# Two-layer transformer trunk with gated FFNs, differential attention and retention

A Trainium2 kernel in Tile, and a series of changes to it. Each change is traced through the code, then its result is given.

The kernel runs six blocks over 256 tokens: FFN, differential attention, FFN, FFN, retention, FFN. `Weights` streams each weight piece by SP DMA into one of six `raw` slots, copies it to a float32r `hi` on ACT (`round`) and subtracts to form `lo` on DVE (`remain`), with four `hi` and four `lo` slots; the last `remain` of a part frees the raws listed in its `frees` and calls `load` again. `oT` and `mT`, the outputs of attention and retention, are lent slots of the same `raw` tag, and `wts.lent` lowers the number of raws that `load` admits. `Flow` is a model clock that decides in which order the Python code issues tasks and weight work. Tile supplies the data dependencies, and the final `keep_order(tc, 0)` chains every engine's instructions in issue order.

## The inputs

The reference program's inputs, by name, type and shape:

~~~text
x: float32 [1, 256, 1024]
ffn1_norm: float32 [2, 1024]
ffn1_w_in: float32 [2, 1024, 5632]
ffn1_w_out: float32 [2, 2816, 1024]
mix_norm: float32 [2, 1024]
ffn2_norm: float32 [2, 1024]
ffn2_w_in: float32 [2, 1024, 5632]
ffn2_w_out: float32 [2, 2816, 1024]
da_w_in: float32 [1, 1024, 3072]
da_q_gain: float32 [1, 64]
da_k_gain: float32 [1, 64]
da_lambda: float32 [1, 4, 64]
da_subln: float32 [1, 128]
da_w_out: float32 [1, 1024, 1024]
rt_w_in: float32 [1, 1024, 6144]
rt_subln: float32 [1, 4, 512]
rt_w_out: float32 [1, 2048, 1024]
sg_w_in: float32 [0, 1024, 6144]
sg_v_gain: float32 [0, 3072]
sg_w_s: float32 [0, 8, 128, 128]
sg_b_s: float32 [0, 8, 128]
sg_w_out: float32 [0, 3072, 1024]
lr_w_in: float32 [0, 1024, 3072]
lr_conv_w: float32 [0, 4, 1536]
lr_conv_b: float32 [0, 1536]
lr_w_a: float32 [0, 12, 128, 128]
lr_b_a: float32 [0, 1536]
lr_w_x: float32 [0, 12, 128, 128]
lr_b_x: float32 [0, 1536]
lr_lambda: float32 [0, 1536]
lr_w_out: float32 [0, 1536, 1024]
~~~

## The kernel

This version passes the check below.

~~~python
import math
from contextlib import ExitStack
import numpy as np
import concourse.bass as bass
import concourse.tile as tile
from concourse import mybir
from concourse.masks import make_identity
from concourse._compat import with_exitstack
F32 = mybir.dt.float32
F32R = mybir.dt.float32r
BF16 = mybir.dt.bfloat16
AF = mybir.ActivationFunctionType
ALU = mybir.AluOpType
AX = mybir.AxisListType
P = 128
D = 1024
T = 256
NT = T // P
KD = D // P
FF = 2816
EPS = 1e-6
DA_H = 8
DH = 64
RT_H = 4
DV = 512
LAM_INIT = 0.8 - 0.6 * math.exp(0.0)
FAR = 1e30
ROOT_D = 32.0
TAIL = 2
C_DIST = 0
C_DEC = 384
C_END = C_DEC + RT_H * 384
def constants():
    c = np.zeros((P, C_END), np.float32)
    p = np.arange(P)[:, None]
    k = np.arange(T)[None, :]
    for off, n, q0 in ((0, P, 0), (P, T, P)):
        d = (q0 + p) - k[:, :n]
        c[:, C_DIST + off : C_DIST + off + n] = np.where(d >= 0, d, FAR)
    for h in range(RT_H):
        log_g = math.log(1.0 - 2.0 ** (-5.0 - h))
        d = k - p
        dec = np.where(d >= 0, np.exp(np.maximum(d, 0) * log_g), 0.0) / 16.0
        at = C_DEC + h * 384
        c[:, at : at + T] = dec
        c[:, at + T : at + 384] = dec[:, :P]
    return c
class Flow:
    SOON = 300
    def __init__(self):
        self.now, self.tasks, self.n = 0.0, [], 0
        self.urgent, self.idle = 0, lambda: None
        self.free = {"DVE": 0.0, "ACT": 0.0}
    def spawn(self, gen):
        task = {"gen": gen, "due": self.now, "done": False, "n": self.n}
        self.n += 1
        self.tasks.append(task)
        self.step(task)
        return task
    def step(self, task):
        try:
            task["due"] = self.now + next(task["gen"])
        except StopIteration:
            task["done"] = True
            self.tasks.remove(task)
    def tick(self, ns):
        self.now += ns
        while due := [t for t in self.tasks if t["due"] <= self.now]:
            self.step(min(due, key=lambda t: (t["due"], t["n"])))
        if not self.urgent:
            self.idle()
    def wait(self, until):
        while self.now < until:
            self.tick(min(200, until - self.now))
    def join(self, *tasks):
        for task in tasks:
            while not task["done"]:
                self.step(task)
    def charge(self, engine, ns):
        self.free[engine] = max(self.now, self.free[engine]) + ns
    def behind(self, engine, until):
        self.free[engine] = max(self.free[engine], until)
    def soon(self, at, by=0):
        return at <= self.now + self.SOON + by
class Timed:
    def __init__(self, flow, key, engine, fixed, each):
        self.flow, self.key, self.engine, self.fixed, self.each = flow, key, engine, fixed, each
    def __getattr__(self, name):
        issue = getattr(self.engine, name)
        def call(*args, **kw):
            n = max(math.prod(x.shape[1:]) for x in args if hasattr(x, "shape"))
            self.flow.charge(self.key, self.fixed + self.each * n)
            return issue(*args, **kw)
        return call
class Weights:
    RAW, PARTS = 6, 4
    def __init__(self, nc, vec, sca, pool, flow):
        self.nc, self.vec, self.sca, self.pool, self.flow = nc, vec, sca, pool, flow
        self.loads, self.specs = [], []
        self.raws, self.ready, self.parts, self.ends = [], [], [], []
        self.live = self.taken = self.freed = self.lent = 0
        self.landed = 0.0
        self.todo, self.rounded = [], []
        flow.idle = self.paced
    def add(self, src, shape, pieces=1, then=None):
        self.loads.append((src, shape, pieces, then))
        return len(self.loads) - 1
    def part(self, raw, pieces=1, first=None, then=None, frees=None):
        self.specs.append((raw, pieces, first, then, (raw,) if frees is None else frees))
    def cols(self, w, c0, n, k0=0, nk=KD, pieces=1):
        src = w[k0 * P : (k0 + nk) * P, c0 : c0 + n].rearrange("(k p) c -> p k c", p=P)
        self.part(self.add([src], [nk, n], pieces), pieces)
    def pair(self, w, c0, c1, n, k0, nk, pieces=1, then=None):
        src = [
            w[k0 * P : (k0 + nk) * P, c : c + n].rearrange("(k p) c -> p k c", p=P) for c in (c0, c1)
        ]
        return self.add(src, [nk, 2 * n], pieces, then)
    def rows(self, w, k0):
        src = w[k0 * P : (k0 + 2) * P, :].rearrange("(k p) c -> p k c", p=P)
        self.part(self.add([src], [2, w.shape[1]]))
    def seven(self, w, ci, cj, n):
        b22 = self.pair(w, *cj, n, 4, 4)
        b12 = self.pair(w, *cj, n, 0, 4, then=(b22 + 1, b22))
        b11 = self.pair(w, *ci, n, 0, 4)
        b21 = self.pair(w, *ci, n, 4, 4)
        self.part(b11, then=(b11, b12), frees=())
        yield
        self.part(b12, frees=())
        yield
        self.part(b21, frees=())
        yield
        self.part(b11, frees=())
        yield
        self.part(b12, first=(b12, b11, b21, ALU.add), frees=(b12, b21))
        yield
        self.part(b11, first=(b11, b11, b22, ALU.subtract))
        yield
        self.part(b22)
        yield
    def load(self, most=1000):
        while len(self.raws) < min(len(self.loads), most) and self.live < self.RAW - self.lent:
            i = len(self.raws)
            parts, shape, pieces, then = self.loads[i]
            raw = self.pool.tile([P] + shape, F32, tag="raw", name=f"raw{i}", bufs=self.RAW)
            n = shape[0] // pieces
            c = shape[-1] // len(parts)
            for k in range(0, shape[0], n):
                for j, part in enumerate(parts):
                    self.nc.sync.dma_start(
                        raw[:, k : k + n, j * c : (j + 1) * c], part[:, k : k + n, :]
                    )
            self.landed = max(self.landed, self.flow.now + 2000) + 1.5 * math.prod(shape)
            self.raws.append(raw)
            self.ready.append(self.landed)
            self.live += 1
            if then:
                self.dma_sum(*then)
    def dma_sum(self, to, by):
        self.nc.gpsimd.dma_start(self.raws[to], self.raws[by], accum_op=ALU.add)
        self.ready[to] = max(self.ready[to], self.ready[by], self.flow.now) + 9000
    def reserve(self, n=1):
        self.lent += n
    def lend(self, name, dtype, shape):
        return self.pool.tile([P] + shape, dtype, tag="raw", name=name, bufs=self.RAW)
    def give_back(self):
        self.lent -= 1
    def haste(self):
        return 2000 * max(0, 3 - (len(self.parts) - len(self.rounded) - self.taken))
    def can_round(self, forced=False):
        if self.todo:
            return True
        i = len(self.parts)
        if i >= min(len(self.specs), self.freed + self.PARTS):
            return False
        self.load()
        raw, _, first, _, _ = self.specs[i]
        need = [raw] if first is None else [raw, *first[1:3]]
        if max(need) >= len(self.raws):
            return False
        return forced or (
            all(self.flow.soon(self.ready[n]) for n in need)
            and (first is None or self.flow.soon(self.flow.free["DVE"], self.haste()))
        )
    def round(self):
        flow = self.flow
        if not self.todo:
            i = len(self.parts)
            raw, pieces, first, _, _ = self.specs[i]
            if first is not None:
                to, a, b, op = first
                flow.behind("DVE", max(self.ready[a], self.ready[b]))
                self.vec.tensor_tensor(self.raws[to], self.raws[a], self.raws[b], op)
                self.ready[to] = flow.free["DVE"]
            shape = self.loads[raw][1]
            hi = self.pool.tile([P] + shape, F32R, tag="hi", name=f"hi{i}", bufs=self.PARTS)
            lo = self.pool.tile([P] + shape, F32R, tag="lo", name=f"lo{i}", bufs=self.PARTS)
            n = shape[0] // pieces
            self.todo = [(i, slice(k, k + n)) for k in range(0, shape[0], n)]
            self.parts.append((hi, lo))
            self.ends.append(0)
        i, ks = self.todo.pop(0)
        raw = self.specs[i][0]
        flow.behind("ACT", self.ready[raw])
        self.sca.copy(self.parts[i][0][:, ks, :], self.raws[raw][:, ks, :])
        self.rounded.append((i, ks, not self.todo, flow.free["ACT"]))
    def remain(self):
        i, ks, last, end = self.rounded.pop(0)
        hi, lo = self.parts[i]
        raw, _, _, then, frees = self.specs[i]
        self.flow.behind("DVE", end)
        self.vec.tensor_tensor(
            lo[:, ks, :], self.raws[raw][:, ks, :], hi[:, ks, :], ALU.subtract
        )
        if last:
            self.ends[i] = self.flow.free["DVE"]
            if then:
                self.ready[then[0]] = max(self.ready[then[0]], self.ends[i])
                self.dma_sum(*then)
            for raw in frees:
                self.raws[raw] = None
                self.live -= 1
            self.load()
    def paced(self):
        flow = self.flow
        while True:
            by = self.haste()
            if self.rounded and flow.soon(self.rounded[0][3]) and flow.soon(flow.free["DVE"], by):
                self.remain()
            elif len(self.rounded) < 2 and flow.soon(flow.free["ACT"], by) and self.can_round():
                self.round()
            else:
                return
    def take(self):
        i = self.taken
        while len(self.ends) <= i or not self.ends[i]:
            if len(self.parts) > i and not (self.todo and self.todo[0][0] == i):
                self.remain()
            else:
                assert self.can_round(True)
                self.round()
        self.taken += 1
        self.flow.wait(self.ends[i] - 400)
        return self.parts[i]
    def free(self, n=1):
        self.freed += n
def issued(tc):
    return tc.nc.cur_bb.bb.instructions
def keep_order(tc, start, *engines):
    before = {}
    dep = mybir.DependencyInfo(mybir.DependencyClass.NoSync, mybir.DependencyReason.DATA)
    for ins in issued(tc)[start:]:
        if engines and ins.engine not in engines:
            continue
        if ins.engine in before:
            tc.add_manual_dep(ins, before[ins.engine], dep, reason="order")
        before[ins.engine] = ins.name
@with_exitstack
def trunk_kernel(ctx: ExitStack, tc: tile.TileContext, io, out: bass.AP):
    nc = tc.nc
    const = ctx.enter_context(tc.tile_pool(name="const", bufs=1))
    wpool = ctx.enter_context(tc.tile_pool(name="wpool", bufs=4))
    act = ctx.enter_context(tc.tile_pool(name="act", bufs=1))
    blkp = ctx.enter_context(tc.tile_pool(name="blkp", bufs=9))
    work = ctx.enter_context(tc.tile_pool(name="work", bufs=2))
    small = ctx.enter_context(tc.tile_pool(name="small", bufs=4))
    psum = ctx.enter_context(tc.tile_pool(name="psum", bufs=8, space=bass.MemoryType.PSUM))
    flow = Flow()
    vec = Timed(flow, "DVE", nc.vector, 160, 1.04)
    sca = Timed(flow, "ACT", nc.scalar, 190, 0.85)
    wts = Weights(nc, vec, sca, wpool, flow)
    def bank(name):
        return psum.tile([P, 512], F32, tag="ps", name=name)
    def blk(name, dtype, shape):
        return blkp.tile([P] + shape, dtype, tag="blk", name=name)
    h = [act.tile([P, D], F32, tag=f"h{t}", name=f"h{t}") for t in range(NT)]
    def load_x(t):
        for n in range(2):
            ns = slice(n * 512, (n + 1) * 512)
            nc.sync.dma_start(h[t][:, ns], io["x"][0, t * P : (t + 1) * P, ns])
    g_row = blk("g_row", F32, [D])[0:1, :]
    nc.sync.dma_start(g_row, io["ffn1_norm"][0:1, :])
    load_x(0)
    ident = const.tile([P, P], F32, name="ident")
    make_identity(nc, ident)
    half = const.tile([P, 8], F32, name="half")
    vec.memset(half, -0.5)
    ones = const.tile([1, P], F32, name="ones")
    vec.memset(ones, 1.0)
    PAIRS = {"a": (2, 3), "b": (5, 6), "c": (8, 9)}
    ITEMS = (
        "u0 u1 a a o0 a a o1 a u4 a o2 a b b o3 b b o4 b u7 b o5 b c c o6 c c o7 c c u10 c o8"
    ).split()
    def plan_ffn(w_in, w_out):
        first = not wts.specs
        cols = lambda j: (j * 256, FF + j * 256)
        pairs = {p: wts.seven(w_in, cols(i), cols(j), 256) for p, (i, j) in PAIRS.items()}
        for item in ITEMS:
            if item in pairs:
                next(pairs[item])
                continue
            j = int(item[1:])
            if item[0] == "u":
                for i in range(2):
                    pieces = (4, 2)[i] if first and j == 0 else 1
                    wts.part(wts.pair(w_in, *cols(j), 256, 4 * i, 4, pieces), pieces)
            else:
                wts.rows(w_out, 2 * j)
        for c in range(FF // 256 - TAIL, FF // 256):
            wts.rows(w_out, 2 * c)
    def plan_tokens(w, c0):
        for i in range(2):
            wts.cols(w, c0, 512, 4 * i, 4)
    plan_ffn(io["ffn1_w_in"][0], io["ffn1_w_out"][0])
    w = io["da_w_in"][0]
    for c0 in (0, D, 512, D + 512, 2 * D, 2 * D + 512):
        plan_tokens(w, c0)
    for c in range(KD // 2):
        wts.rows(io["da_w_out"][0], 2 * c)
    plan_ffn(io["ffn2_w_in"][0], io["ffn2_w_out"][0])
    plan_ffn(io["ffn1_w_in"][1], io["ffn1_w_out"][1])
    w = io["rt_w_in"][0]
    for hd in range(RT_H):
        plan_tokens(w, 2 * D + hd * DV)
        wts.cols(w, hd * 256, 256)
        wts.cols(w, D + hd * 256, 256)
        plan_tokens(w, 2 * D + RT_H * DV + hd * DV)
    for c in range(RT_H * DV // 256):
        wts.rows(io["rt_w_out"][0], 2 * c)
    plan_ffn(io["ffn2_w_in"][1], io["ffn2_w_out"][1])
    def mm(ps, lhsT, rhs, start, stop, more=False):
        nc.tensor.matmul(ps, lhsT=lhsT, rhs=rhs, start=start, stop=stop, skip_group_check=more)
        flow.tick(7 + rhs.free_size() / 2.4 if lhsT.dtype == F32R else 7 + rhs.free_size() / 0.6)
    xn = [None]
    def mm_tokens(ps, t, part, k0, nk, first, last):
        hi, lo = part
        for k in range(nk):
            xh = xn[0][:, k0 + k, t * P : (t + 1) * P]
            xl = xn[0][:, k0 + k, T + t * P : T + (t + 1) * P]
            mm(ps, xh, hi[:, k, :], first and k == 0, False)
            mm(ps, xl, hi[:, k, :], False, False)
            mm(ps, xh, lo[:, k, :], False, last and k == nk - 1)
    def mm_product(ps, left, part, more=False):
        hi, lo = part
        for k in range(KD // 2):
            lh, ll = left(k)
            mm(ps, lh, hi[:, k, :], k == 0 and not more, False, more)
            mm(ps, ll, hi[:, k, :], False, False, more)
            mm(ps, lh, lo[:, k, :], False, k == KD // 2 - 1, more)
        wts.free()
    def mm_cols(ps, part, c):
        hi, lo = part
        cs = slice(c * P, (c + 1) * P)
        for k in range(KD):
            both = [
                (ps, hi[:, k, cs], xn[0][:, k, :], k == 0, k == KD - 1),
                (ps[:, :T], lo[:, k, cs], xn[0][:, k, :T], False, False),
            ]
            for args in reversed(both) if k == KD - 1 else both:
                mm(*args)
    def transposes(name, src, n):
        pt = bank(name)
        for j in range(n):
            nc.tensor.transpose(pt[:, j * P : (j + 1) * P], src[:, j * P : (j + 1) * P], ident)
        flow.now += 115 * n
        return pt
    def proj_tokens(each, before=(None, None)):
        ws = [wts.take() for _ in range(2)]
        for t in range(NT):
            if before[t] is not None:
                flow.join(before[t])
            ps = bank(f"pj{flow.n}_{t}")
            for i, part in enumerate(ws):
                mm_tokens(ps, t, part, 4 * i, 4, i == 0, i == 1)
                if t == NT - 1:
                    wts.free()
            each(t, ps)
    def split_to(hi, lo, src):
        sca.copy(hi, src)
        flow.behind("DVE", flow.free["ACT"])
        vec.tensor_tensor(lo, src, hi, ALU.subtract)
    def sum_halves(out_ap, ps, name):
        rest = work.tile([P, T], F32, tag="hh", name=f"rest_{name}", bufs=4)
        sca.copy(rest, ps[:, T:])
        flow.behind("DVE", flow.free["ACT"])
        vec.tensor_tensor(out_ap, ps[:, :T], rest, ALU.add)
    def load_gain(src, scale=1.0, n=D, tag="gain"):
        g = work.tile([P, n], F32, tag=tag, name=f"g{flow.n}_{src.tensor.name}", bufs=1)
        nc.sync.dma_start(g, src.partition_broadcast(P))
        if scale != 1.0:
            vec.tensor_scalar_mul(g, g, scale)
        return g
    ssp = {}
    def square_half(t, n, name):
        if n == 0:
            ssp[t] = small.tile([P, 2], F32, tag=f"ssp{t}", name=f"ssp_{name}{t}", bufs=2)
        junk = work.tile([P, 512], BF16, tag="junk", name=f"junk_{name}{t}{n}", bufs=1)
        sca.activation(
            junk,
            h[t][:, n * 512 : (n + 1) * 512],
            AF.Square,
            scale=1.0 / ROOT_D,
            accum_out=ssp[t][:, n : n + 1],
        )
    def inv_rms(ss_ap, n, name):
        r = small.tile([P, n], F32, tag=f"r{n}", name=f"r_{name}")
        nc.gpsimd.tensor_tensor(r, ss_ap, half[:, :n], ALU.pow)
        return r
    def new_xn(name):
        return act.tile([P, KD, 2 * T], F32R, tag="xn", name=f"xn_{name}")
    xs = {}
    def norm_transpose(t, dst, gain, name, sums=None):
        v = small.tile([P, 1], F32, tag="ssv", name=f"v_{name}{t}")
        vec.tensor_scalar(v, ssp[t][:, 0:1], ssp[t][:, 1:2], EPS, ALU.add, ALU.add)
        r = inv_rms(v, 1, f"{name}{t}")
        x = xs[t] = blk(f"xs_{name}{t}", F32, [2, 512])
        for n in range(2):
            sl = slice(n * 512, (n + 1) * 512)
            vec.scalar_tensor_tensor(x[:, n, :], h[t][:, sl], r, gain[n], ALU.mult, ALU.mult)
        yield 3200
        for n in range(2):
            pt = transposes(f"pt_{name}{t}{n}", x[:, n, :], 4)
            split_to(
                dst[:, n * 4 : n * 4 + 4, t * P : (t + 1) * P],
                dst[:, n * 4 : n * 4 + 4, T + t * P : T + (t + 1) * P],
                pt.rearrange("p (k c) -> p k c", c=P),
            )
            if n == 0:
                yield 600
        if t == NT - 1:
            flow.urgent -= 1
            if sums is not None:
                sums.append(flow.spawn(sums_transpose(sums, name)))
    def sums_transpose(sums, name):
        x0, x1 = xs[0], xs[1]
        yield 500
        ab = blk(f"ab_{name}", F32, [2, 512])
        cd = blk(f"cd_{name}", F32, [2, 512])
        vec.tensor_tensor(ab[:, 0, :], x1[:, 1, :], x1[:, 0, :], ALU.subtract)
        vec.scalar_tensor_tensor(
            ab[:, 1, :], ab[:, 0, :], -1.0, x0[:, 0, :], ALU.mult, ALU.subtract
        )
        vec.tensor_tensor(cd[:, 0, :], x0[:, 0, :], x1[:, 0, :], ALU.subtract)
        vec.scalar_tensor_tensor(
            cd[:, 1, :], x0[:, 1, :], -1.0, ab[:, 1, :], ALU.mult, ALU.subtract
        )
        for i, src in ((2, cd), (1, ab), (0, ab), (3, cd)):
            yield max(1000, flow.free["DVE"] - flow.now + 500)
            pt = transposes(f"ps_{name}{i}", src[:, i % 2, :], 4)
            s = blk(f"sum_{name}{i}", F32R, [2, 4, P])
            split_to(s[:, 0], s[:, 1], pt.rearrange("p (k c) -> p k c", c=P))
            sums[i] = s
    class OutProj:
        def __init__(self, nk, src, coef, name, gain, last=False, sums=None):
            self.nk, self.src, self.coef, self.name = nk, src, coef, name
            self.gain, self.last, self.sums = gain, last, sums
            self.ys = None
        def mms(self, t, c0, n, c, part):
            hi, lo = part
            y = self.ys[t, c0 // 512][:, c0 % 512 : c0 % 512 + n]
            for k in range(2):
                kk = 2 * c + k
                ah, al = self.src(kk)
                ah, al = ah[:, t * P : (t + 1) * P], al[:, t * P : (t + 1) * P]
                cs = slice(c0, c0 + n)
                more = self.last and (t, c0 // 512) == (NT - 1, 1)
                mm(y, ah, hi[:, k, cs], kk == 0, False, more)
                mm(y, al, hi[:, k, cs], False, False, more)
                mm(y, ah, lo[:, k, cs], False, kk == self.nk - 1, more)
        def chunk(self, c):
            if self.ys is None:
                self.ys = {
                    (t, i): bank(f"y_{self.name}{t}{i}") for t in range(NT) for i in range(2)
                }
            part = wts.take()
            for t in range(NT):
                for i in range(2):
                    self.mms(t, i * 512, 512, c, part)
            wts.free()
        def finish(self):
            name, last = self.name, self.last
            pieces = [[(0, 512), (512, 512)] for _ in range(NT)]
            if last:
                pieces[-1][1:] = [(512, 256), (768, 256)]
            tails = [wts.take() for _ in range(TAIL)]
            tasks = []
            if not last:
                xn[0] = new_xn(name)
            for t in range(NT):
                for c0, n in pieces[t]:
                    if not last and (t, c0) == (0, 512):
                        flow.urgent += 1
                    for i, part in enumerate(tails):
                        self.mms(t, c0, n, self.nk // 2 - TAIL + i, part)
                        if t == NT - 1 and c0 + n == D:
                            wts.free()
                    cs = slice(c0, c0 + n)
                    y = self.ys[t, c0 // 512][:, c0 % 512 : c0 % 512 + n]
                    vec.scalar_tensor_tensor(
                        h[t][:, cs], y, self.coef, h[t][:, cs], ALU.mult, ALU.add
                    )
                    if last:
                        nc.sync.dma_start(out[0, t * P : (t + 1) * P, cs], h[t][:, cs])
                    else:
                        square_half(t, c0 // 512, name)
                if not last:
                    halves = [self.gain[:, :512], self.gain[:, 512:]]
                    tasks.append(
                        flow.spawn(norm_transpose(t, xn[0], halves, name, self.sums))
                    )
            return tasks
    def out_proj(nk, src, coef, name, gain, sums=None):
        y = OutProj(nk, src, coef, name, gain, sums=sums)
        for c in range(nk // 2 - TAIL):
            y.chunk(c)
        return y.finish()
    def new_sums():
        return [None] * 4
    def ffn(name, before, sums, next_gain, next_sums=None, last=False):
        hT, done, ends = {}, {}, {}
        def gate(tag, src, sign=1.0):
            s = work.tile([P, 256], F32, tag="s", name=f"s_{tag}")
            sca.activation(s, src[:, :256], AF.Silu, scale=sign)
            flow.behind("DVE", flow.free["ACT"])
            g = work.tile([P, 256], F32, tag="hh", name=f"g_{tag}", bufs=4)
            if sign == 1.0:
                vec.tensor_tensor(g, src[:, 256:], s, ALU.mult)
            else:
                vec.scalar_tensor_tensor(g, src[:, 256:], sign, s, ALU.mult, ALU.mult)
            return g, flow.free["DVE"]
        def finish_unit(j, gs):
            yield max(g[1] for g in gs) - flow.now + 500
            pt = bank(f"ptg_{name}{j}")
            for i in range(2):
                for t in range(NT):
                    at = (2 * i + t) * P
                    nc.tensor.transpose(
                        pt[:, at : at + P], gs[t][0][:, i * P : (i + 1) * P], ident
                    )
            flow.now += 300
            hT[j] = blk(f"hT_{name}{j}", F32R, [2, 2, T])
            split_to(hT[j][:, :, 0, :], hT[j][:, :, 1, :], pt.rearrange("p (i c) -> p i c", c=T))
            ends[j] = flow.free["DVE"]
        def unit(j):
            ws, gs = [], []
            for t in range(NT):
                if j == 0:
                    flow.join(before[t])
                if t == 0:
                    ws = [wts.take() for _ in range(2)]
                ps = bank(f"ps_{name}{j}{t}")
                for i, part in enumerate(ws):
                    mm_tokens(ps, t, part, 4 * i, 4, i == 0, i == 1)
                    if t == NT - 1:
                        wts.free()
                gs.append(gate(f"{name}{j}{t}", ps))
                if name == "f0" and j == t == 0:
                    keep_order(tc, opening)
            done[j] = flow.spawn(finish_unit(j, gs))
        def units(i, j):
            yield
            flow.join(sums[-1])
            tag = f"{name}{i}"
            def x(t, k0):
                ts, tl = slice(t * P, (t + 1) * P), slice(T + t * P, T + (t + 1) * P)
                return lambda k: (xn[0][:, k0 + k, ts], xn[0][:, k0 + k, tl])
            def s(n):
                return lambda k: (sums[n][:, 0, k, :], sums[n][:, 1, k, :])
            def out_of(what, ps):
                to = work.tile([P, 512], F32, tag="xs", name=f"{what}_{tag}", bufs=3)
                sca.copy(to, ps)
                return to, flow.free["ACT"]
            b1 = bank(f"b1_{tag}")
            mm_product(b1, x(0, 0), wts.take())
            p1, copied = out_of("p1", b1)
            yield
            b3 = bank(f"b3_{tag}")
            mm_product(b3, s(2), wts.take())
            p7, seven = out_of("p7", b3)
            yield
            b2 = bank(f"b2_{tag}")
            mm_product(b2, x(0, 4), wts.take())
            flow.behind("DVE", copied)
            vec.tensor_tensor(p1, b2, p1, ALU.add)
            g11 = gate(f"{tag}_11", p1)
            yield
            flow.wait(copied)
            mm_product(b1, s(1), wts.take(), True)
            u2, copied = out_of("u2", b1)
            yield
            flow.wait(seven)
            mm_product(b3, x(1, 4), wts.take(), True)
            flow.behind("DVE", copied)
            vec.tensor_tensor(u2, b3, u2, ALU.add)
            g21 = gate(f"{tag}_21", u2)
            done[i] = flow.spawn(finish_unit(i, (g11, g21)))
            yield
            flow.wait(copied)
            mm_product(b1, s(0), wts.take(), True)
            vec.scalar_tensor_tensor(p7, b1, -1.0, p7, ALU.mult, ALU.subtract)
            summed = flow.free["DVE"]
            g22 = gate(f"{tag}_22", p7)
            yield
            flow.wait(summed)
            mm_product(b1, s(3), wts.take(), True)
            g12 = gate(f"{tag}_12", b1, -1.0)
            done[j] = flow.spawn(finish_unit(j, (g12, g22)))
            yield
        def src(k):
            flow.join(done[k // 2])
            flow.wait(ends[k // 2])
            return hT[k // 2][:, k % 2, 0, :], hT[k // 2][:, k % 2, 1, :]
        y = OutProj(FF // P, src, 0.5, f"{name}o", next_gain, last, next_sums)
        pairs = {p: units(*ij) for p, ij in PAIRS.items()}
        for p in pairs.values():
            next(p)
        for item in ITEMS:
            if item in pairs:
                next(pairs[item])
            else:
                {"u": unit, "o": y.chunk}[item[0]](int(item[1:]))
        return y.finish()
    def attention(before, next_gain, next_sums):
        dist = const.tile([P, 384], F32, name="dist")
        nc.sync.dma_start(dist, io["consts"][:, C_DIST : C_DIST + 384])
        gq = const.tile([P, 1], F32, name="gq")
        gk = const.tile([P, 1], F32, name="gk")
        go = const.tile([P, 1], F32, name="go")
        for m in range(2):
            ms = slice(m * DH, (m + 1) * DH)
            nc.sync.dma_start(gq[ms, :], io["da_q_gain"].rearrange("a d -> d a"))
            nc.sync.dma_start(gk[ms, :], io["da_k_gain"].rearrange("a d -> d a"))
        nc.sync.dma_start(go, io["da_subln"].rearrange("a d -> d a"))
        vec.tensor_scalar_mul(gk, gk, math.sqrt(DH))
        vec.tensor_scalar_mul(go, go, math.sqrt(2 * DH) * (1.0 - LAM_INIT))
        lam = work.tile([P, 4, DH], F32, tag="a", name="lam")
        nc.sync.dma_start(lam, io["da_lambda"][0].partition_broadcast(P))
        lp = const.tile([P, 2, DH], F32, name="lp")
        vec.tensor_tensor(lp, lam[:, 0::2, :], lam[:, 1::2, :], ALU.mult)
        ls = const.tile([P, 2], F32, name="ls")
        vec.tensor_reduce(ls, lp, AX.X, ALU.add)
        le = const.tile([P, 2], F32, name="le")
        sca.activation(le, ls, AF.Exp)
        nlam = const.tile([P, 1], F32, name="nlam")
        vec.tensor_scalar(nlam, le[:, 1:2], le[:, 0:1], LAM_INIT, ALU.subtract, ALU.subtract)
        def grouped_norm(ps, ng, dim, name, w0, w1):
            sq = work.tile([P, 512], F32, tag="xs", name=f"sq_{name}", bufs=3)
            sca.activation(sq, ps, AF.Square)
            ss = small.tile([P, ng], F32, tag=f"ss{ng}", name=f"ss_{name}")
            vec.tensor_reduce(ss, sq.rearrange("p (g d) -> p g d", d=dim), AX.X, ALU.add)
            vec.tensor_scalar_add(ss, ss, dim * EPS)
            r = inv_rms(ss, ng, name)
            yield w0
            qn = work.tile([P, 512], F32, tag="xs", name=f"qn_{name}", bufs=3)
            vec.tensor_tensor(
                qn.rearrange("p (g d) -> p g d", d=dim),
                ps.rearrange("p (g d) -> p g d", d=dim),
                r.unsqueeze(2).broadcast_to([P, ng, dim]),
                ALU.mult,
            )
            yield w1
            return transposes(f"ptn_{name}", qn, 4).rearrange("p (j c) -> p j c", c=P)
        def heads_norm(t, ps, dst, gcol, name):
            pt = yield from grouped_norm(ps, 8, DH, name, 4000, 7000)
            sca.activation(dst[:, :, t * P : (t + 1) * P], pt, AF.Identity, scale=gcol)
        def proj_heads(gcol, name, before=(None, None)):
            dst = blk(f"T_{name}", F32, [4, T])
            tasks = []
            proj_tokens(
                lambda t, ps: tasks.append(
                    flow.spawn(heads_norm(t, ps, dst, gcol, f"{name}{t}"))
                ),
                before,
            )
            return dst, tasks
        sides = (slice(0, P), slice(P, 384))
        def head(g, hh, qT, kT, need, wait, res):
            yield wait
            flow.join(*need)
            slope = 2.0 ** (-8.0 * (g * 4 + hh + 1) / DA_H)
            z = small.tile([P, 4], F32, tag="z", name=f"z_{g}{hh}")
            ps_ = []
            for m in range(2):
                name = f"{g}{hh}{m}"
                ms = slice(m * DH, (m + 1) * DH)
                ps = bank(f"s_{name}")
                nc.tensor.matmul(
                    ps[:, 0:P], lhsT=qT[ms, hh, 0:P], rhs=kT[ms, hh, 0:P], start=True, stop=True
                )
                nc.tensor.matmul(
                    ps[:, P:384], lhsT=qT[ms, hh, P:T], rhs=kT[ms, hh, :], start=True, stop=True
                )
                flow.now += 650
                sb = work.tile([P, 384], F32, tag="a", name=f"sb_{name}")
                vec.scalar_tensor_tensor(sb, dist, -slope, ps[:, :384], ALU.mult, ALU.add)
                nm = small.tile([P, 2], F32, tag="nm", name=f"nm_{name}")
                p = work.tile([P, 384], F32, tag="sb"[m], name=f"p_{name}")
                for t, cs in enumerate(sides):
                    vec.tensor_reduce(nm[:, t : t + 1], sb[:, cs], AX.X, ALU.max, negate=True)
                    sca.activation(
                        p[:, cs],
                        sb[:, cs],
                        AF.Exp,
                        bias=nm[:, t : t + 1],
                        accum_out=z[:, 2 * m + t : 2 * m + t + 1],
                    )
                ps_.append(p)
            yield (2500, 5000)[g]
            rz = small.tile([P, 4], F32, tag="rz", name=f"rz_{g}{hh}")
            vec.reciprocal(rz, z)
            vec.tensor_scalar(rz[:, 2:4], rz[:, 2:4], nlam, None, ALU.mult)
            a = work.tile([P, 384], F32, tag="att", name=f"att_{g}{hh}")
            for t, cs in enumerate(sides):
                vec.tensor_scalar(
                    ps_[1][:, cs], ps_[1][:, cs], rz[:, 2 + t : 3 + t], None, ALU.mult
                )
                vec.scalar_tensor_tensor(
                    a[:, cs], ps_[0][:, cs], rz[:, t : t + 1], ps_[1][:, cs], ALU.mult, ALU.add
                )
            yield (6500, 5500)[g]
            pt = transposes(f"pa_{g}{hh}", a, 3)
            if hh % 2 == 0:
                res[g, hh // 2] = blk(f"aT_{g}{hh}", F32, [2, 384])
            sca.copy(res[g, hh // 2][:, hh % 2, :], pt[:, :384])
        aTs, oT = {}, {}
        def values(g, v, need, outs):
            po = [bank(f"po_{g}{t}") for t in range(NT)]
            for hh in range(4):
                flow.join(need[hh])
                if hh == 0:
                    yield (800, 5000)[g]
                aT = aTs[g, hh // 2][:, hh % 2, :]
                hs = slice(hh * P, (hh + 1) * P)
                for t, cs, vt, first, last in (
                    (0, slice(0, P), 0, True, True),
                    (1, slice(P, T), 0, True, False),
                    (1, slice(T, 384), 1, False, True),
                ):
                    nc.tensor.matmul(
                        po[t][:, hs], lhsT=aT[:, cs], rhs=v[:, vt, hs], start=first, stop=last
                    )
                flow.now += 670
                yield 0
            norms = [flow.spawn(values_norm(g, t, po[t], outs)) for t in range(NT)]
            yield 0
            flow.join(*norms)
        def values_norm(g, t, po, outs):
            wait = (2500, (3500, 4500)[t])[g]
            pt = yield from grouped_norm(po, 4, 2 * DH, f"o{g}{t}", 3500, wait)
            hi = outs[:, :, 0, t * P : (t + 1) * P]
            lo = outs[:, :, 1, t * P : (t + 1) * P]
            sca.activation(hi, pt, AF.Identity, scale=go)
            flow.behind("DVE", flow.free["ACT"])
            vec.scalar_tensor_tensor(lo, pt, go, hi, ALU.mult, ALU.subtract)
        heads = {}
        wts.reserve(2)
        for g in range(2):
            qT, tq = proj_heads(gq, f"q{g}", before if g == 0 else (None, None))
            kT, tk = proj_heads(gk, f"k{g}")
            waits = [(11000, 12000)[g] + 4000 * hh for hh in range(4)]
            heads[g] = [
                flow.spawn(head(g, hh, qT, kT, tq + tk, wait, aTs)) for hh, wait in enumerate(waits)
            ]
        tv = []
        for g in range(2):
            v = blk(f"v_{g}", F32, [NT, 512])
            proj_tokens(lambda t, ps, v=v: sca.copy(v[:, t, :], ps))
            oT[g] = wts.lend(f"oT_{g}", F32R, [4, 2, T])
            tv.append(flow.spawn(values(g, v, heads[g], oT[g])))
        def src(k):
            flow.join(tv[k // 4])
            if k == 4 and wts.lent == 2:
                wts.give_back()
            return oT[k // 4][:, k % 4, 0, :], oT[k // 4][:, k % 4, 1, :]
        ready = out_proj(KD, src, 1.0, "dao", next_gain, next_sums)
        wts.give_back()
        return ready
    def retention(before, next_gain, next_sums):
        mT, done = [], []
        def mix(hd, v, qk, sg, sub, dec, pair):
            yield 4000
            sT = bank(f"sT_{hd}")
            for cs, ks, qs in (
                (slice(0, T), slice(0, P), slice(0, T)),
                (slice(T, 384), slice(P, T), slice(P, T)),
            ):
                for dk in range(2):
                    nc.tensor.matmul(
                        sT[:, cs],
                        lhsT=qk[:, 2 + dk, ks],
                        rhs=qk[:, dk, qs],
                        start=dk == 0,
                        stop=dk == 1,
                    )
            flow.now += 1300
            pT = work.tile([P, 384], F32, tag="att", name=f"pT_{hd}")
            vec.tensor_tensor(pT, sT[:, :384], dec, ALU.mult)
            ph = work.tile([P, 384], F32R, tag="s", name=f"ph_{hd}")
            pl = work.tile([P, 384], F32R, tag="b", name=f"pl_{hd}")
            split_to(ph, pl, pT)
            yield 3500
            po = [bank(f"rpo_{hd}{t}") for t in range(NT)]
            for t, cs, vt, first, last in (
                (0, slice(0, P), 0, True, True),
                (1, slice(P, T), 0, True, False),
                (1, slice(T, 384), 1, False, True),
            ):
                for lhs, rhs in ((ph, 0), (ph, 1), (pl, 0)):
                    nc.tensor.matmul(
                        po[t],
                        lhsT=lhs[:, cs],
                        rhs=v[rhs][:, vt, :],
                        start=first and lhs is ph and rhs == 0,
                        stop=last and lhs is pl,
                    )
            flow.now += 2000
            rs = []
            for t in range(NT):
                junk = work.tile([P, 512], BF16, tag="junk", name=f"rj_{hd}{t}", bufs=1)
                ss = small.tile([P, 1], F32, tag="ssr", name=f"ssr_{hd}{t}")
                sca.activation(junk, po[t], AF.Square, accum_out=ss)
                vec.tensor_scalar_add(ss, ss, DV * EPS)
                rs.append(inv_rms(ss, 1, f"rt{hd}{t}"))
            yield from gated(hd, po, rs, sg, pair)
        def gated(hd, po, rs, sg, pair):
            while len(gates[hd]) < NT:
                yield 1000
            ms = []
            for t in range(NT):
                m = work.tile([P, 512], F32, tag="xs", name=f"m_{hd}{t}", bufs=3)
                vec.scalar_tensor_tensor(m, po[t], rs[t], sg[:, t, :], ALU.mult, ALU.mult)
                ms.append(m)
            yield 4500
            for t in range(NT):
                pt = transposes(f"ptm_{hd}{t}", ms[t], 4).rearrange("p (j c) -> p j c", c=P)
                split_to(
                    pair[:, :, 0, t * P : (t + 1) * P], pair[:, :, 1, t * P : (t + 1) * P], pt
                )
                yield 0
        gates = {}
        wts.reserve(1)
        for hd in range(RT_H):
            if hd > 0:
                wts.reserve(1)
            dec = work.tile([P, 384], F32, tag="dec", name=f"dec_{hd}", bufs=1)
            nc.sync.dma_start(dec, io["consts"][:, C_DEC + hd * 384 : C_DEC + (hd + 1) * 384])
            sub = load_gain(io["rt_subln"][0, hd], math.sqrt(DV), DV, "sub")
            v = [blk(f"rv_{hd}{i}", F32R, [NT, DV]) for i in range(2)]
            proj_tokens(
                lambda t, ps: split_to(v[0][:, t, :], v[1][:, t, :], ps),
                before if hd == 0 else (None, None),
            )
            qk = blk(f"rqk_{hd}", F32, [4, T])
            for i in range(2):
                part = wts.take()
                for c in range(2):
                    ps = bank(f"pqk_{hd}{i}{c}")
                    mm_cols(ps, part, c)
                    if c == 1:
                        wts.free()
                    sum_halves(qk[:, 2 * i + c, :], ps, f"qk{hd}{i}{c}")
            sg = blk(f"sg_{hd}", F32, [NT, DV])
            pair = wts.lend(f"mT_{hd}", F32R, [4, 2, T])
            mT.append(pair)
            gates[hd] = []
            done.append(flow.spawn(mix(hd, v, qk, sg, sub, dec, pair)))
            def gate(t, ps):
                sca.activation(sg[:, t, :], ps, AF.Silu)
                vec.tensor_tensor(sg[:, t, :], sg[:, t, :], sub, ALU.mult)
                gates[hd].append(t)
            proj_tokens(gate)
        def src(k):
            flow.join(done[k // 4])
            if RT_H - wts.lent < k // 4:
                wts.give_back()
            return mT[k // 4][:, k % 4, 0, :], mT[k // 4][:, k % 4, 1, :]
        ready = out_proj(RT_H * DV // P, src, 1.0, "rto", next_gain, next_sums)
        wts.give_back()
        return ready
    wts.load(1)
    load_x(1)
    wts.load()
    warm = bank("warm")
    for _ in range(3):
        nc.tensor.transpose(warm[:, :P], ident, ident)
    g0 = [bank(f"g0{n}") for n in range(2)]
    for n in range(2):
        nc.tensor.matmul(
            g0[n], lhsT=ones, rhs=g_row[:, n * 512 : (n + 1) * 512], start=True, stop=True
        )
    for _ in range(3):
        nc.tensor.transpose(warm[:, :P], ident, ident)
    xn[0] = new_xn("in")
    flow.urgent += 1
    ready = []
    opening = len(issued(tc))
    for n in range(2):
        square_half(0, n, "in")
    sums = new_sums()
    ready.append(flow.spawn(norm_transpose(0, xn[0], g0, "in")))
    for _ in range(4):
        wts.round()
    for _ in range(2):
        wts.remain()
    flow.join(ready[0])
    for _ in range(2):
        wts.remain()
    for n in range(2):
        square_half(1, n, "in")
    for _ in range(4):
        wts.round()
    wts.remain()
    ready.append(flow.spawn(norm_transpose(1, xn[0], g0, "in", sums)))
    for _ in range(3):
        wts.remain()
    ready = ffn("f0", ready, sums, load_gain(io["mix_norm"][0]))
    sums = new_sums()
    ready = attention(ready, load_gain(io["ffn2_norm"][0]), sums)
    then = new_sums()
    ready = ffn("f1", ready, sums, load_gain(io["ffn1_norm"][1]), then)
    ready = ffn("f2", ready, then, load_gain(io["mix_norm"][1]))
    sums = new_sums()
    ready = retention(ready, load_gain(io["ffn2_norm"][1]), sums)
    ffn("f3", ready, sums, None, last=True)
    keep_order(tc, 0)
    assert wts.freed == len(wts.specs) and not flow.tasks
_INS = [
    "x", "ffn1_norm", "ffn1_w_in", "ffn1_w_out", "mix_norm", "ffn2_norm", "ffn2_w_in", "ffn2_w_out",
    "da_w_in", "da_q_gain", "da_k_gain", "da_lambda", "da_subln", "da_w_out",
    "rt_w_in", "rt_subln", "rt_w_out",
]
def kernel(**inputs):
    import concourse.bacc as _bacc
    from concourse.bass_utils import run_bass_kernel_spmd as _run
    nc = _bacc.Bacc("TRN2", target_bir_lowering=False, num_devices=1)
    arrays, io = {}, {}
    given = {n: np.ascontiguousarray(inputs[n]) for n in _INS} | {"consts": constants()}
    for name, a in given.items():
        arrays[f"in_{name}_dram"] = a
        io[name] = nc.dram_tensor(
            f"in_{name}_dram", a.shape, mybir.dt.from_np(a.dtype), kind="ExternalInput"
        ).ap()
    out = nc.dram_tensor("out_0_dram", (1, T, D), F32, kind="ExternalOutput").ap()
    with tile.TileContext(nc) as tc:
        trunk_kernel(tc, io, out)
    r = _run(nc, [arrays], core_ids=[0])
    return r.results[0]["out_0_dram"]
~~~

## The check

Each version is built for the chip and then run in the instruction-level simulator with its race detector on. The run must end, and the outputs must be finite and agree with the reference within bounds. A version can fail by a data race (a PSUM bank conflict among them), a semaphore race, a deadlock, NaN or inf, wrong values, a read of memory that it has not written, or a refusal by the build. The simulator fills memory that was never written with NaN and refuses most reads of bytes that still belong to an earlier tile. Tile gives a tile its slot at its first write; tiles of one tag take their slots in the order in which the code first writes them, while other ready work may be reordered; a deadlock over slots is found when the kernel is built.

## Change 1, to the kernel above

~~~diff
--- before.py
+++ after.py
@@ -752,7 +752,6 @@
             flow.behind("DVE", flow.free["ACT"])
             vec.scalar_tensor_tensor(lo, pt, go, hi, ALU.mult, ALU.subtract)
         heads = {}
-        wts.reserve(2)
         for g in range(2):
             qT, tq = proj_heads(gq, f"q{g}", before if g == 0 else (None, None))
             kT, tk = proj_heads(gk, f"k{g}")
@@ -837,10 +836,7 @@
                 )
                 yield 0
         gates = {}
-        wts.reserve(1)
         for hd in range(RT_H):
-            if hd > 0:
-                wts.reserve(1)
             dec = work.tile([P, 384], F32, tag="dec", name=f"dec_{hd}", bufs=1)
             nc.sync.dma_start(dec, io["consts"][:, C_DEC + hd * 384 : C_DEC + (hd + 1) * 384])
             sub = load_gain(io["rt_subln"][0, hd], math.sqrt(DV), DV, "sub")
@@ -921,7 +917,7 @@
     sums = new_sums()
     ready = retention(ready, load_gain(io["ffn2_norm"][1]), sums)
     ffn("f3", ready, sums, None, last=True)
-    keep_order(tc, 0)
+    keep_order(tc, 0, mybir.EngineType.SP, mybir.EngineType.PE)
     assert wts.freed == len(wts.specs) and not flow.tasks
 _INS = [
     "x", "ffn1_norm", "ffn1_w_in", "ffn1_w_out", "mix_norm", "ffn2_norm", "ffn2_w_in", "ffn2_w_out",
~~~

The change removes every `wts.reserve` call while keeping `lend` and `give_back`, and limits the final `keep_order` to the SP and PE queues. Two things are to be checked: whether each `oT` and `mT` tile can get a `raw` slot without waiting on work ordered behind it on SP or PE, and whether the `raw` loads admitted once `wts.lent` is negative can all get slots.

While `wts.lent` is 0, each `remain` that lowers `self.live` calls `self.load()` at once, so six unreleased raws precede every `oT` first write in tag order. A release needs a `round` copy on ACT and a subtraction on DVE, both unchained, and the `hi` and `lo` slots of the part four earlier. For `oT[0]` that part is a value projection's, which reads `xn`. `oT[1]` is written within chunk 0, behind `oT[0]` and six raws, and needs two releases, so the parts four earlier are chunk 1's or earlier, and chunks 0 and 1 read `oT[0]`. No SP or PE instruction that waits for the tile is needed.

Both conditional `give_back` tests stay false, so the closing calls make `wts.lent` -1, then -2, and `load` admits seven, then eight raws. A surplus DMA holds SP until the next part that frees a raw is subtracted. Parts go in fixed order and fit six slots, so the loads needed up to that part precede the surplus. Projections reading `xn` release raws for `mT[0]` to `mT[2]`. `mT[3]` is first read at `k` = 12, after six chunks that free those three tiles and all eight `rt_w_out` raws.

Verdict: it passes the check.

Result: the version passed the check.

## Change 2, on top of change 1

~~~diff
--- before.py
+++ after.py
@@ -917,7 +917,7 @@
     sums = new_sums()
     ready = retention(ready, load_gain(io["ffn2_norm"][1]), sums)
     ffn("f3", ready, sums, None, last=True)
-    keep_order(tc, 0, mybir.EngineType.SP, mybir.EngineType.PE)
+    keep_order(tc, 0, mybir.EngineType.SP, mybir.EngineType.DVE)
     assert wts.freed == len(wts.specs) and not flow.tasks
 _INS = [
     "x", "ffn1_norm", "ffn1_w_in", "ffn1_w_out", "mix_norm", "ffn2_norm", "ffn2_w_in", "ffn2_w_out",
~~~

The change makes the final `keep_order` chain the SP and DVE queues instead of SP and PE, with the `wts.reserve` calls still absent. Two things are to be checked: whether the `remain` subtractions that release `raw` slots for `oT` and `mT` come ahead, in DVE order, of instructions needing those tiles, and whether SP loads admitted under a negative `wts.lent` wait only on releases that can happen.

`wts.lent` is 0 in `attention` until its closing `give_back`, so `load` refills to six live raws, and each `remain` that lowers `self.live` calls `self.load()` itself. When `values_norm` issues `sca.activation(hi, pt, AF.Identity, scale=go)`, the first write of `oT[0]`, six raws stand ahead of it in tag order and none of their releasing subtractions has been issued. The next DVE instruction is `vec.scalar_tensor_tensor(lo, pt, go, hi, ALU.mult, ALU.subtract)`, with no `tick` between the two.

The DVE chain therefore puts every later `remain` behind that `lo`. The activation waits for one of six `raw` slots. Each of these six, held by a raw, is freed only by a `remain` subtraction. That subtraction is behind `lo`, and `lo` reads the `hi` that the activation has not written. ACT is unchained, so `round` copies can run ahead until the four `hi` slots are full, but a copy alone frees no raw.

No `give_back` has run by then, so `wts.lent` is not yet negative. The surplus SP loads belong to later blocks, and the circle closes before them.

Verdict: it deadlocks.

Result: the version deadlocked.

~~~text
DeadlockException: Deadlock detected!
Tile hi56_2386 (needed by I-2388, InstTensorCopy from kernel.py::93) is waiting for a slot of tag 'hi' of pool 'wpool' (bufs=4); all of that tag's slots are held by hi52_2043, hi53_2073, hi54_2135, hi55_2262.
Tile oT_0_2160 (needed by I-2243, InstActivation from kernel.py::93) is waiting for a slot of tag 'raw' of pool 'wpool' (bufs=6); all of that tag's slots are held by raw46_1764, raw47_1821, raw48_1910, raw49_2081, raw50_2117, raw51_2147.
If the tiles on a line above must be live at the same time, raise bufs= for their tag or give some of them another tag.
  line 939, in kernel: with tile.TileContext(nc) as tc:
~~~

## Change 3, to the kernel above

~~~diff
--- before.py
+++ after.py
@@ -752,7 +752,6 @@
             flow.behind("DVE", flow.free["ACT"])
             vec.scalar_tensor_tensor(lo, pt, go, hi, ALU.mult, ALU.subtract)
         heads = {}
-        wts.reserve(2)
         for g in range(2):
             qT, tq = proj_heads(gq, f"q{g}", before if g == 0 else (None, None))
             kT, tk = proj_heads(gk, f"k{g}")
~~~

The change deletes `wts.reserve(2)` from `attention`, leaving its `lend` and `give_back` calls, the reservations in `retention` and the ordering of every engine. Two things are to be checked: whether `oT` can get a `raw` slot from releases that precede its first write in each engine's order, and whether the count in `wts.lent` that reaches `retention` still leaves a slot for each `mT` tile.

With no reservation `wts.lent` is 0 in `attention`, and each `remain` that lowers `self.live` calls `self.load()` at once, which brings it back to six. The first write of `oT[0]` is `sca.activation(hi, pt, AF.Identity, scale=go)` in `values_norm`. Six raws precede it in tag order, and every subtraction that would release one is issued after it. The DVE instruction issued directly after the activation is the `lo` one, which reads `hi`.

`keep_order(tc, 0)` chains DVE, so those subtractions stand behind `lo`. The activation waits for a `raw` slot, all six slots wait for subtractions, the subtractions wait for `lo`, and `lo` waits for the activation. No step can go first.

The test `k == 4 and wts.lent == 2` is false, so the closing `give_back` leaves -1. The four reservations in `retention` then count 0, 1, 2, 3, one fewer than the `mT` tiles in use. This second miscount lies later in every chain than `oT[0]`, so the build deadlocks on `oT[0]` first.

Verdict: it deadlocks.

Result: the version deadlocked.

~~~text
DeadlockException: Deadlock detected!
Tile oT_0_2160 (needed by I-2243, InstActivation from kernel.py::93) is waiting for a slot of tag 'raw' of pool 'wpool' (bufs=6); all of that tag's slots are held by raw46_1764, raw47_1821, raw48_1910, raw49_2081, raw50_2117, raw51_2147.
If the tiles on a line above must be live at the same time, raise bufs= for their tag or give some of them another tag.
  line 942, in kernel: with tile.TileContext(nc) as tc:
~~~

## Change 4, on top of change 1

~~~diff
--- before.py
+++ after.py
@@ -158,9 +158,8 @@
     def dma_sum(self, to, by):
         self.nc.gpsimd.dma_start(self.raws[to], self.raws[by], accum_op=ALU.add)
         self.ready[to] = max(self.ready[to], self.ready[by], self.flow.now) + 9000
-    def reserve(self, n=1):
-        self.lent += n
     def lend(self, name, dtype, shape):
+        self.lent += 1
         return self.pool.tile([P] + shape, dtype, tag="raw", name=name, bufs=self.RAW)
     def give_back(self):
         self.lent -= 1
@@ -917,7 +916,7 @@
     sums = new_sums()
     ready = retention(ready, load_gain(io["ffn2_norm"][1]), sums)
     ffn("f3", ready, sums, None, last=True)
-    keep_order(tc, 0, mybir.EngineType.SP, mybir.EngineType.PE)
+    keep_order(tc, 0, mybir.EngineType.SP)
     assert wts.freed == len(wts.specs) and not flow.tasks
 _INS = [
     "x", "ffn1_norm", "ffn1_w_in", "ffn1_w_out", "mix_norm", "ffn2_norm", "ffn2_w_in", "ffn2_w_out",
~~~

The change drops `reserve`, makes `lend` increment `wts.lent` itself, and limits the final `keep_order` to the SP queue. Two things are to be checked: whether `oT` and `mT` can get `raw` slots when `load` has already filled them before `lend` is called, and whether the `give_back` conditions in both `src` functions keep `wts.lent` equal to the number of lent tiles still in use.

At the first `lend` six raws are loaded and `wts.lent` becomes 1, so `load` admits nothing until `self.live` is below 5. `oT[0]` needs one release. `oT[1]`, with `wts.lent` at 2, needs two at most. The releasing copies and subtractions are issued later, but only SP is chained, so ACT and DVE may run them first. They need `hi` and `lo` slots of parts four earlier: value projections reading `xn`, or chunks 0 and 1 reading `oT[0]`. For each `mT` they need projections reading `xn` or chunks reading an earlier `mT`. None depends on the waiting tile, and the raws concerned are loaded ahead of it on SP.

In `attention` the count reaches 2. `k == 4` first occurs in `finish`, after chunks 0 and 1 issued all reads of `oT[0]`, and gives 1; the closing call gives 0. In `retention` it reaches 4. `RT_H - wts.lent < k // 4` holds as 0 < 1, 1 < 2 and 2 < 3 at `k` = 4, 8 and 12, each after the previous tile's reads, and the closing call gives 0.

Verdict: it passes the check.

Result: the version passed the check.

## Change 5, on top of change 4

~~~diff
--- before.py
+++ after.py
@@ -916,7 +916,7 @@
     sums = new_sums()
     ready = retention(ready, load_gain(io["ffn2_norm"][1]), sums)
     ffn("f3", ready, sums, None, last=True)
-    keep_order(tc, 0, mybir.EngineType.SP)
+    keep_order(tc, 0, mybir.EngineType.SP, mybir.EngineType.Activation)
     assert wts.freed == len(wts.specs) and not flow.tasks
 _INS = [
     "x", "ffn1_norm", "ffn1_w_in", "ffn1_w_out", "mix_norm", "ffn2_norm", "ffn2_w_in", "ffn2_w_out",
~~~

The change adds the Activation queue to the final `keep_order`, which so far chained SP alone, while `lend` still increments `wts.lent` when called. Two things are to be checked: whether the first Activation write to each `oT` and `mT` tile waits only on `raw` releases whose `round` copies precede it in that queue, and whether SP loads ordered after those tiles' first writes can still proceed.

The first `lend` follows the first value projection, with six raws loaded and `freed` at 42 + 10 = 52. The first `da_w_out` part was already copied and subtracted; the second has only now become eligible for `round`. `tick` runs all due tasks before `self.idle()`. `head(1, 0)` is due 12000 ns after the key projection, and the value projection took 48 × 220 ns plus 1.27 µs of transposes, so the next `tick` reaches it. Its two `flow.now += 650` pass the 800 of `values`. The `yield 0` steps and `flow.join(*norms)` then issue the first activation into `oT[0]` inside that same `tick`, ahead of the second part's copy.

On the ACT chain the activation waits for one of six `raw` slots. The next release is that part's subtraction, which reads the `hi` its copy writes, and the copy stands behind the activation.

A later SP load follows `oT[0]` in tag order and frees no slot. The `Exp` activations behind the stuck write stop too, so the score tiles of tag `a` stay held.

Verdict: it deadlocks.

Result: the version deadlocked.

~~~text
DeadlockException: Deadlock detected!
Tile oT_0_2160 (needed by I-2243, InstActivation from kernel.py::93) is waiting for a slot of tag 'raw' of pool 'wpool' (bufs=6); all of that tag's slots are held by raw46_1764, raw47_1821, raw48_1910, raw49_2081, raw50_2117, raw51_2147.
Tile sb_130_2327 (needed by I-2328, InstTensorScalarPtr from kernel.py::93) is waiting for a slot of tag 'a' of pool 'work' (bufs=2); all of that tag's slots are held by sb_120_2278, sb_121_2289.
If the tiles on a line above must be live at the same time, raise bufs= for their tag or give some of them another tag.
  line 938, in kernel: with tile.TileContext(nc) as tc:
~~~

## Change 6, to the kernel above

~~~diff
--- before.py
+++ after.py
@@ -752,7 +752,6 @@
             flow.behind("DVE", flow.free["ACT"])
             vec.scalar_tensor_tensor(lo, pt, go, hi, ALU.mult, ALU.subtract)
         heads = {}
-        wts.reserve(2)
         for g in range(2):
             qT, tq = proj_heads(gq, f"q{g}", before if g == 0 else (None, None))
             kT, tk = proj_heads(gk, f"k{g}")
@@ -921,7 +920,7 @@
     sums = new_sums()
     ready = retention(ready, load_gain(io["ffn2_norm"][1]), sums)
     ffn("f3", ready, sums, None, last=True)
-    keep_order(tc, 0)
+    keep_order(tc, 0, mybir.EngineType.SP)
     assert wts.freed == len(wts.specs) and not flow.tasks
 _INS = [
     "x", "ffn1_norm", "ffn1_w_in", "ffn1_w_out", "mix_norm", "ffn2_norm", "ffn2_w_in", "ffn2_w_out",
~~~

The change deletes `wts.reserve(2)` from `attention`, keeps the reservations in `retention`, and limits the final `keep_order` to the SP queue. Two things are to be checked: whether the `raw` slots that `oT` needs are released by work that does not depend on `oT` or on later SP loads, and whether `wts.lent` on entry to `retention` leaves every `mT` tile a slot it can obtain.

In `attention` `wts.lent` is 0 and `load` keeps six raws live, so each `oT` first write waits for a release issued after it. That release is a copy on ACT and a subtraction on DVE, neither chained, on a raw whose SP load is already ahead. Its `hi` and `lo` slots come from the part four earlier. For `oT[0]` that is a value projection's, reading `xn`; for `oT[1]`, written within chunk 0 behind `oT[0]` and six raws, two releases are needed, and the parts four earlier are chunk 1's or earlier; chunks 0 and 1 read `oT[0]`. The waiting tile feeds none of these.

The closing `give_back` leaves -1, so `load` admits seven raws until `retention`. The seventh DMA holds SP until the next part that frees a raw is subtracted, and, as parts go in fixed order and fit six slots, the loads needed up to that part precede it. The reservations then count 0, 1, 2, 3. Projections reading `xn` release the raws ahead of `mT[0]` to `mT[2]`. For `mT[3]` three tiles and three raws fill six slots, but chunks 0 and 1 read only `mT[0]` and then free it. The give-backs at `k` = 8 and 12 and the closing one return the count to 0.

Verdict: it passes the check.

Result: the version passed the check.

## Change 7, on top of change 1

~~~diff
--- before.py
+++ after.py
@@ -752,6 +752,7 @@
             flow.behind("DVE", flow.free["ACT"])
             vec.scalar_tensor_tensor(lo, pt, go, hi, ALU.mult, ALU.subtract)
         heads = {}
+        wts.reserve(2)
         for g in range(2):
             qT, tq = proj_heads(gq, f"q{g}", before if g == 0 else (None, None))
             kT, tk = proj_heads(gk, f"k{g}")
@@ -917,7 +918,7 @@
     sums = new_sums()
     ready = retention(ready, load_gain(io["ffn2_norm"][1]), sums)
     ffn("f3", ready, sums, None, last=True)
-    keep_order(tc, 0, mybir.EngineType.SP, mybir.EngineType.PE)
+    keep_order(tc, 0)
     assert wts.freed == len(wts.specs) and not flow.tasks
 _INS = [
     "x", "ffn1_norm", "ffn1_w_in", "ffn1_w_out", "mix_norm", "ffn2_norm", "ffn2_w_in", "ffn2_w_out",
~~~

The change restores `wts.reserve(2)` in `attention` and the final `keep_order` over all engines, while `retention` still lends its `mT` tiles without reserving. Two things are to be checked: whether the two reservations and their `give_back` calls leave `oT` its `raw` slots throughout `attention`, and whether each `mT` tile's slot is released by instructions ahead of its first write in every engine's order.

`wts.reserve(2)` sets the limit in `load` to four raws. The q and k projections consume eight parts before `oT[0]` is lent, so the surplus raws are gone and two slots stand free for `oT[0]` and `oT[1]`. At `k == 4` the count falls to 1, after chunks 0 and 1 issued all reads of `oT[0]`, and the closing call makes it 0. `attention` holds.

`retention` starts with `wts.lent` at 0 and lends without counting. Each `remain` that lowers `self.live` calls `self.load()`, so six raws are always live. `gated` writes `mT[0]` first through `split_to`: `sca.copy(hi, src)` on ACT, then directly `vec.tensor_tensor(lo, src, hi, ALU.subtract)` on DVE. Six raws precede that copy in tag order, and all their releasing subtractions are issued after it.

Every engine is chained, so those subtractions stand behind `lo` on DVE. The copy into `mT[0]` waits for one of six `raw` slots, each slot waits for a subtraction, the subtractions wait for `lo`, and `lo` waits for the copy. The circle has no free slot to open it.

Verdict: it deadlocks.

Result: the version deadlocked.

~~~text
DeadlockException: Deadlock detected!
Tile mT_0_5506 (needed by I-5652, InstTensorCopy from kernel.py::93) is waiting for a slot of tag 'raw' of pool 'wpool' (bufs=6); all of that tag's slots are held by raw125_5411, raw126_5445, raw127_5477, raw128_5522, raw129_5600, raw130_5634.
If the tiles on a line above must be live at the same time, raise bufs= for their tag or give some of them another tag.
  line 940, in kernel: with tile.TileContext(nc) as tc:
~~~
